# A change to a kernel

A Trainium2 kernel in raw Bass. Each change is traced through the code before it is run; then its result is given, and at the end why.

## The inputs

From the reference program:

~~~python
D_MODEL = 1024
BATCH = 1
SEQ = 256
DEPTH = 2
HEAD_DIM = 64
N_FOX = 6
N_DSA = 5
N_SB = 5
N_IDX_HEADS = 8
IDX_DIM = 64
TOPK_MAX = 256
N_MEM = 256
N_CA_HEADS = 4
CA_HEAD_DIM = 128
D_FF = 2816
ROPE_THETA = 10000.0
Q_BLOCK = 128
NORM_EPS = 1e-6
N_BRANCH = 3
HALF_STEP = 0.5
FGATE_BIAS_OFFSET = 3.0
FOX_W = N_FOX * HEAD_DIM
DSA_W = N_DSA * HEAD_DIM
SB_W = N_SB * HEAD_DIM
CA_W = N_CA_HEADS * CA_HEAD_DIM
IN_SPLITS = (3 * FOX_W, N_FOX, 3 * DSA_W, N_IDX_HEADS * IDX_DIM, IDX_DIM, N_IDX_HEADS, 3 * SB_W, N_BRANCH * D_MODEL)
D_IN = 3 * FOX_W + N_FOX + 3 * DSA_W + N_IDX_HEADS * IDX_DIM + IDX_DIM + N_IDX_HEADS + 3 * SB_W + N_BRANCH * D_MODEL
MIX_WIDTH = D_MODEL
SSD_HEADS = 8
SSD_HEAD_DIM = 64
SSD_INNER = SSD_HEADS * SSD_HEAD_DIM
SSD_GROUPS = 2
SSD_STATE = 128
SSD_CONV = 4
SSD_CHUNK = 256
SSD_XBC = SSD_INNER + 2 * SSD_GROUPS * SSD_STATE
SC_HEADS = 4
SC_HEAD_DIM = 64
SC_WIDTH = SC_HEADS * SC_HEAD_DIM
SC_CONV = 3
NSA_HEADS = 4
NSA_HEAD_DIM = 64
def setup_inputs(seed=0):
    out = dict(first_inputs(seed))
    for name, value in second_inputs(seed + 1).items():
        if name != "x":
            out[name + "_2"] = value
    return out
def setup_inputs(seed=0):
    import zlib
    import numpy as np
    out = dict(_drawn_inputs(seed))
    spreads = {}
    factors = {'ca_norm': 6.855,
     'mem_norm': 6.093,
     'ssd_d_2': 5.052,
     'ssd_norm_w_2': 3.205,
     'cmp_k_pos_2': 64.0,
     'cmp_v_pos_2': 28.475,
     'ffn_norm_w_2': 3.147,
     'ffn_conv_b_2': 3.199,
     'final_norm_w_2': 8.691,
     'ffn2_norm': 3.374}
    for name, (base, spread) in spreads.items():
        noise = np.random.default_rng([zlib.crc32(name.encode()), seed]).standard_normal(out[name].shape)
        drawn = base * np.exp(spread * noise) if base else spread * noise
        out[name] = jnp.asarray(drawn.astype(out[name].dtype))
    for name, factor in factors.items():
        out[name] = (out[name] * factor).astype(out[name].dtype)
    return out
~~~

## The kernel

This version passes the check below. Parts that the changes do not touch are left out, as marked.

~~~python
import numpy as np
import concourse.bass as bass
from concourse import mybir
import itertools
from contextlib import ExitStack
F32 = mybir.dt.float32
I32 = mybir.dt.int32
ALU = mybir.AluOpType
ACT = mybir.ActivationFunctionType
AX = mybir.AxisListType
P = 128
D = 1024
S = 256
# ... lines 14 to 26 left out
N_J = 11
# ... lines 28 to 50 left out
def constants():
# ... lines 52 to 60 left out
    inv1 = np.power(np.float32(10000.0), -np.arange(half, dtype=np.float32) * np.float32(2.0 / HD)).astype(np.float32)
    inv2 = (np.float32(1.0) / np.power(np.float32(10000.0), np.arange(half, dtype=np.float32) / np.float32(half))).astype(np.float32)
# ... lines 63 to 114 left out
def build(nc, io, out, plan, found):
    const_at, _ = constants()
    n_const = sum(w for _, w in const_at.values())
    ctx = ExitStack()
    with ctx:
# ... lines 120 to 146 left out
        bank = [ctx.enter_context(nc.psum_tensor(f"bank{i}", [P, 512], F32)) for i in range(8)]
        def K(name, a=0, b=None):
            o, w = const_at[name]
            return consts[:, o + a:o + (w if b is None else b)]
# ... lines 151 to 173 left out
        zS, lS, lbS, LS = (cw(N_SB, TRI) for _ in range(4))
# ... lines 175 to 180 left out
        nsc, npT = cw(T, 2 * NSA_H, S), cw(2 * NSA_H, TRI)
        sx = work[:, T * 2 * NSA_H * S:T * 2 * NSA_H * S + 8 * S].rearrange("p (a b) -> p a b", b=S)
        ca = Carve(arena)
        fqT, fkT, dqT, dkT, iqT, ikT, sqT, skT = (ca(k, S) for k in (3, 3, 3, 3, 4, 1, 3, 3))
        V_F, V_FF, V_D = 0, FOX_W, FOX_W + N_FOX
        V_IW = V_D + DSA_W
        V_S = V_IW + N_IDX
        vtok = ca(T, V_S + SB_W)
        oT = ca(C, S)
        xr = ca(2, S)
        ca = Carve(arena)
        cqT, ckT, cv, coT = ca(CA_H, S), ca(CA_H, S), ca(T, CA_W), ca(CA_H, S)
        ca = Carve(arena)
        zT, xbc, scm = ca(4, S), ca(8, S), ca(6, S)
        nqT, kvT, ksT, kwT = ca(2, S), ca(1, S), ca(1, S), ca(1, S)
        vtok2 = ca(T, 148)
        cmpX = ca(CMP_BLOCK, N_CMP)
        yT = ca(C, S)
        pcT = ca(NSA_H, S)
        xr2 = ca(2, S)
        hid, kcT, vcs = ca(2, 16), ca(16), ca(64)
        g3 = gates[:, :, :].rearrange("p a b -> p (a b)")
        cg = Carve(g3)
        mT, cbT, xdt, zE = cg(SSD_H, TRI), cg(2, TRI), cg(T, SSD_W), cg(4, S)
        cg = Carve(g3)
        x_in = cg(T, D)
        Tg = g3[:, 0:N_J * 4 * P].rearrange("p (j i s) -> p j i s", i=4, s=P)
        ca = Carve(arena)
        sums = [ca(4, 512) for _ in range(3)]
        mem_rows, mem_sq = ca(T, D), ca(T, D)
        ang = mem_sq.rearrange("p t (f s) -> p t f s", s=S)[:, :, 0:2, :]
        trn = mem_sq.rearrange("p t (f s) -> p t f s", s=S)[:, :, 2:4, :]
        posf = ca(S)
        Th = work[:, 22 * S:22 * S + 2048].rearrange("p (i c s) -> p i c s", i=4, s=P)
        snaps = [t_[:, :, :].rearrange("p a b -> p (a b)").rearrange("p (i s) -> p i s", s=P) for t_ in (dmask, topw)]
        cg = Carve(g3)
        final_gain, out_rows = cg(D), cg(T, D)
        cs_ = Carve(small)
        ms, rstd, nhalf = cs_(2), cs_(2), cs_(2)
        ms2, rstd2, gg = cs_(2), cs_(2), cs_(C)
        mem_ss, mem_ms, mem_rstd = cs_(2), cs_(2), cs_(2)
        smax, ssum, mx8 = cs_(8), cs_(8), cs_(8)
        lf, lfn, lf2, lf3, cq = (cs_(T, 8) for _ in range(5))
        g12, g12e = cs_(T, 12), cs_(T, 12)
        cmpS = cs_(T, NSA_H, 16)
        anegs = cs_(8)
        hidE = cs_(2, N_CMP)
        BC2_DMAS, VEC2_DMAS = 7, 24
        sem = {name: ctx.enter_context(nc.semaphore(name)) for name in (
            [f"weights_in{r}" for r in range(RING)]
            + ["ident_in", "x_in0", "x_in1", "consts_in",
               "rows1_in", "rows2_in", "bcast_in",
               "positions_in", "mem_in",
               "down_used",
               "acc_done",
               "up_done",
               "proj_done",
               "gate_done",
               "cmp_done",
               "attn_done",
               "pt_done",
               "dve_released",
               "act_released",
               "gu_ready",
               "x_ready",
               "xg_ready",
               "sq_done",
               "sums_ready",
               "mean_summed",
# ... lines 250 to 256 stand in the diff
               "gate_sigmoid",
               "gate_ready",
               "mem_squared", "mem_rstd_done", "mem_scaled", "mem_ready", "memg_ready",
               "softplus_in", "softplus_out",
               "exp_in", "exp_out",
               "sigmoid_in", "sigmoid_out",
               "operand_ready",
               "pool_ready",
               "sin_in", "sin_out",
               "final_in", "out_ready", "out_stored"])}
        where = {}
        seen_at = {}
        def seen(engine, kind):
            i = seen_at.get((engine, kind), 0)
            seen_at[engine, kind] = i + 1
            return bank[where[kind][i]]
        def whole(name, o, count):
            return [(name, i, [(o + P * i, P)]) for i in range(count)]
        UP1 = (whole("fq", O_FQ, 3) + whole("fk", O_FK, 3) + whole("iq", O_IQ, 4)
               + [("ik", 0, [(O_IK, HD), (O_IK, HD)])] + whole("dq", O_DQ, 2) + whole("dk", O_DK, 2)
               + [("dsq", 2, [(O_DQ + 2 * P, HD), (O_SQ + 2 * P, HD)]),
                  ("dsk", 2, [(O_DK + 2 * P, HD), (O_SK + 2 * P, HD)])]
               + whole("sq", O_SQ, 2) + whole("sk", O_SK, 2))
        DEST1 = dict(fq=fqT, fk=fkT, iq=iqT, ik=ikT, dq=dqT, dk=dkT, sq=sqT, sk=skT, dsq=dqT, dsk=dkT)
        ROPED1 = dict(iq=P, ik=P, dq=P, dk=P, dsq=HD, dsk=HD)
        ROPED2 = dict(kv=HD, nq=P, kw=P)
        TOK1 = [[(O_FV, 256, V_F)],
                [(O_FV + 256, P + N_FOX, V_F + 256), (O_IW, N_IDX, V_IW)],
                [(O_DV, 160, V_D)], [(O_DV + 160, 160, V_D + 160)],
                [(O_SV, 160, V_S)], [(O_SV + 160, 160, V_S + 160)]]
        Z2, X2, S2, Q2 = whole("z", Z_Z, 4), whole("xbc", Z_X, 8), whole("sc", Z_SC, 6), whole("nq", Z_Q, 2)
        KV2, KW2 = ("kv", 0, [(Z_KC, P)]), ("kw", 0, [(Z_KS, HD), (Z_KW, HD)])
        SLOTS2A = [S2[0:2], S2[2:4], [KV2, KW2], Q2, X2[0:2]]
        SLOTS2B = [X2[2:4]]
        SLOTS2C = [X2[4:6], X2[6:8], S2[4:6]]
        SLOTS2Z = [Z2[0:2], Z2[2:4]]
        OUT2 = (4, 5, 6, 7, 0, 1, 2, 3)
        TOK2 = [(Z_DT, 8, 0), (Z_VS, HD, 8), (Z_VW, HD, 8 + HD), (Z_NG, 12, 8 + 2 * HD)]
        EARLY = 4
        EARLY_S = 3
        N_F = D_FF // P
        SETS = ((4, 2, 3), (5, 6, 7))
        PASS = ((0,), (1, 2), (3, 4), (5, 6), (7, 8), (9, 10))
        DOWN_P = (("P1", 0, 0), ("P6", 0, 1), ("P7", 1, 0), ("P4", 1, 1), ("P5", 2, 0), ("P3", 2, 1), ("P2", 3, 0))
        def gain(name, l, c=0):
            i = ("ffn1", "mix", "ca", "mem", "ffn2").index(name)
            return gains[:, 16 * i + 8 * l + c:16 * i + 8 * l + c + 1]
        def gain2(l, at, c=0):
            return vecs2[:, l, at + c:at + c + 1]
        def pairs(seq):
            return [seq[i:i + 2] for i in range(0, len(seq), 2)]
        def tile_parts(tiles):
            parts = []
            for j, (_, _, cols) in enumerate(tiles):
                a = j * P
                for o, w in cols:
                    parts.append((a, o, w))
                    a += w
            return parts
        def tok_parts(cols):
            parts, a = [], 0
            for o, w, _ in cols:
                parts.append((a, o, w))
                a += w
            return parts
        def blocks_up(r):
            w = ring[r][:, :].rearrange("p (c n) -> p c n", n=S)
            return w[:, 0:4, 0:P], w[:, 4:8, 0:P], w[:, 0:4, P:S], w[:, 4:8, P:S]
        def blocks_down(r, js):
            w = ring[r][:, :].rearrange("p (j k d n) -> p j k d n", k=2, d=2, n=S)
            return w[:, 0:js, 0, 0, :], w[:, 0:js, 1, 0, :], w[:, 0:js, 0, 1, :], w[:, 0:js, 1, 1, :]
        def sums_of(i, n_, js):
            return [sums[i % 3][:, k, 0:js * n_].rearrange("p (j n) -> p j n", n=n_) for k in range(4)]
        sum_slots = []
# ... lines 331 to 333 left out
        class Loader:
# ... lines 335 to 370 left out
            def ffn_s(self, w_gu, w_down, l):
                for f in range(N_F):
                    self.cols(w_gu, l, [(0, f * P, P), (P, f * P + D_FF, P)],
                              ("up_done", 2) if f < EARLY_S else ("product_done", 7))
                for half in range(2):
                    for js in PASS:
                        last = js == PASS[-1]
                        r = self.slot(("acc_done", 4) if last else ("down_used", 1))
                        v = ring[r][:, :].rearrange("p (c d n) -> p c d n", d=2, n=S)
                        rows_ = w_down[l, 2 * P * js[0]:2 * P * (js[-1] + 1), :].rearrange("(c p) n -> p c n", p=P)
                        for d in range(2):
                            a = 512 * d + S * half
                            self.sp.dma_start(v[:, 0:2 * len(js), d, :], rows_[:, :, a:a + S])\
                                .then_inc(sem[f"weights_in{r}"], 16)
        @block.sync
        def _(sp):
# ... lines 387 to 394 left out
            for l in range(DEPTH):
                ld.ffn_s(io["ffn1_w_gu"], io["ffn1_w_down"], l)
# ... lines 397 to 422 left out
                ld.ffn_s(io["ffn2_w_gu"], io["ffn2_w_down"], l)
# ... lines 424 to 451 left out
        class Slots:
            def __init__(self, n):
                self.n, self.g = n, 0
            def next(self, loads):
# ... lines 456 to 458 left out
                self.r, self.loaded = r, (name, self.n(name, 16 * loads))
                return ring[r][:, :], (sem[name], self.loaded[1])
# ... lines 461 to 465 left out
        def _(pe):
# ... lines 467 to 514 left out
            class Down:
# ... lines 516 to 525 left out
                def load(self, s):
                    view, loaded = slots.next(2 if self.rows(2 * s + 1) < P else 1)
                    pe.wait_ge(*loaded)
# ... lines 529 to 557 left out
            def ffn(ff):
                n_f = -(-ff // P)
                base = n.value("gu_ready")
                for f in range(n_f):
                    width = min(P, ff - f * P)
                    view, loaded = slots.next(2)
                    view = view.rearrange("p (c n) -> p c n", n=S)
                    pe.wait_ge(*loaded)
# ... lines 566 to 574 left out
            def proj(tiles_all):
                for i, tiles in enumerate(pairs(tiles_all)):
                    view, loaded = slots.next(len(tile_parts(tiles)))
                    view = view.rearrange("p (c n) -> p c n", n=S)
                    pe.wait_ge(*loaded)
# ... lines 580 to 586 left out
            def tokens(loads, width, src, kind="proj_done", releaser="dve_released"):
                view, loaded = slots.next(loads)
                view = view.rearrange("p (c n) -> p c n", n=S)
                pe.wait_ge(*loaded)
# ... lines 591 to 593 left out
            def gate_tiles(count):
                for _ in range(count // 2):
                    view, loaded = slots.next(1)
                    view = view.rearrange("p (c n) -> p c n", n=S)
                    pe.wait_ge(*loaded)
# ... lines 599 to 611 left out
            def turn_into_bank():
                i = turns[0]
                turns[0] += 1
                if i >= 2:
                    pe.wait_ge(sem["turn_kept"], i - 1)
                return bank[i % 2]
            def mem_turn(f):
                if 14 <= f < 18:
# ... lines 620 to 627 left out
                    mm.then_inc(sem["turn_done"], 1)
            def vec_turn(f):
                if f in (16, 18):
# ... lines 631 to 635 left out
                    mm.then_inc(sem["turn_done"], 1)
            def ffn_s(between=None):
                gu0 = n.value("gu_ready")
                for f in range(EARLY_S):
                    view, loaded = slots.next(2)
                    view = view.rearrange("p (c n) -> p c n", n=S)
                    pe.wait_ge(*loaded)
                    for half in range(2):
                        b = free("up_done", "gu_ready" if half else "dve_released")
                        up(b, view, half * P, P, xg, first=(f == 0 and half == 0)).then_inc(sem["up_done"], 1)
                        norm_step(2 * f + half)
                pe.wait_ge(sem["t_ready"], n("t_ready"))
                for f in range(EARLY_S, N_F):
                    slots.next(2)
                    a11, a12, a21, a22 = blocks_up(slots.r)
                    i = len(sum_slots)
                    s1, s2, s3, s4 = sums_of(i, P, 4)
                    ra, rb, rc = (bank[k][:, 0:P] for k in SETS[f % 2])
                    b11, b12, b21, b22 = hT[:, 0:4, 0:P], hT[:, 0:4, P:S], hT[:, 4:8, 0:P], hT[:, 4:8, P:S]
                    t1, t2, t3, t4 = (Th[:, k, :, :] for k in range(4))
                    pe.wait_ge(sem["sums_made"], i + 1)
                    pe.wait_ge(sem["gu_ready"], gu0 + f - 1)
                    snap0 = n.value("snapped")
                    for a, b_, out_, snap, start in ((a11, b11, ra, 0, True), (s1, t1, rc, 0, True), (s2, t2, ra, 1, False),
                                                     (s4, b22, rc, 2, False), (s3, t3, ra, 3, False),
                                                     (a12, b21, rb, 0, True), (a22, t4, ra, 4, False)):
                        if snap:
                            pe.wait_ge(sem["snapped"], snap0 + snap)
                        for c in range(4):
                            mm = pe.matmul(out_, a[:, c, :], b_[:, c, :], start=(start and c == 0), stop=(c == 3),
                                           skip_group_check=True)
                        mm.then_inc(sem["product_done"], 1)
                    n("snapped", 4)
                    sum_slots.append((slots.loaded, ("product_done", n("product_done", 7)), (slots.r, None)))
                    if between:
                        between(f)
                down_s(gu0)
                banks.all_free()
                n("gu_ready", gu0 + N_F - n.value("gu_ready"))
                chunk_order[0] = (4, 5, 0, 1, 6, 7, 2, 3)
            def down_s(gu0):
                tg0 = n.value("tg_ready")
                for half in range(2):
                    if half == 0:
                        pe.wait_ge(sem["gu_ready"], gu0 + N_F - 1)
                    for js in PASS:
                        slots.next(2)
                        a11, a12, a21, a22 = blocks_down(slots.r, len(js))
                        i = len(sum_slots)
                        s1, s2, s3, s4 = sums_of(i, S, len(js))
                        pe.wait_ge(sem["sums_made"], i + 1)
                        if half == 0:
                            pe.wait_ge(sem["tg_ready"], tg0 + js[-1] + 1)
                        stat = dict(P1=a11, P2=a12, P3=s4, P4=a22, P5=s1, P6=s2, P7=s3)
                        def product(name, where_, part, k):
                            j = js[k]
                            moving = dict(P1=guT[:, 2 * j, 0:P], P2=guT[:, 2 * j + 1, 0:P], P3=guT[:, 2 * j + 1, P:S],
                                          P4=Tg[:, j, 3, :], P5=Tg[:, j, 0, :], P6=Tg[:, j, 1, :], P7=Tg[:, j, 2, :])[name]
                            for m in range(2):
                                mm = pe.matmul(bank[4 * half + where_][:, S * part + P * m:S * part + P * (m + 1)],
                                               stat[name][:, k, P * m:P * (m + 1)], moving,
                                               start=(j == 0 and part == 0 and m == 0), stop=(j == N_J - 1),
                                               skip_group_check=True)
                            return mm
                        if js != PASS[-1]:
                            for k in range(len(js)):
# ... lines 702 to 705 left out
                        else:
                            for name, where_, part in DOWN_P:
                                for k in range(len(js)):
# ... lines 709 to 712 left out
                        sum_slots.append((slots.loaded, done, (slots.r, len(js))))
                n("tg_ready", N_J)
            def two_banks(groups, products):
                bs = [free("attn_done") for _ in groups]
# ... lines 717 to 736 left out
            def attention1():
# ... lines 738 to 813 left out
                for m in range(C):
                    if m % 2 == 0:
                        view, loaded = slots.next(10)
                        view = view.rearrange("p (m k n) -> p m k n", m=2, k=C)
                        pe.wait_ge(*loaded)
# ... lines 819 to 823 left out
                    two = [free("proj_done") for _ in range(2)]
# ... lines 825 to 833 left out
            def memory():
                pe.wait_ge(sem["memg_ready"], n("memg_ready"))
                for j in range(2):
                    view, loaded = slots.next(1)
                    view = view.rearrange("p (c n) -> p c n", n=S)
                    pe.wait_ge(*loaded)
# ... lines 840 to 845 left out
                for j in range(2):
                    view, loaded = slots.next(1)
                    view = view.rearrange("p (c n) -> p c n", n=S)
                    pe.wait_ge(*loaded)
# ... lines 850 to 880 left out
            def mixer2():
                def tiles_of(slots_, kind="proj_done", releaser="dve_released"):
                    for tiles in slots_:
                        view, loaded = slots.next(len(tile_parts(tiles)))
                        view = view.rearrange("p (c n) -> p c n", n=S)
                        pe.wait_ge(*loaded)
                        for j, (name, i, _) in enumerate(tiles):
# ... lines 888 to 895 left out
                def pair_heads(products):
                    bs = [free("attn_done") for _ in range(2)]
# ... lines 898 to 924 left out
                for half in range(2):
                    view, loaded = slots.next(2)
                    view = view.rearrange("p (j n) -> p j n", n=P)
                    pe.wait_ge(*loaded)
# ... lines 929 to 954 left out
                bs = [free("attn_done") for _ in range(2)]
# ... lines 956 to 1029 left out
            for l in range(DEPTH):
                ffn_s(mem_turn if l == 0 else None)
# ... lines 1032 to 1034 left out
                for cols in TOK1:
                    tokens(len(cols), sum(w for _, w, _ in cols), hT)
                attention1()
                memory()
                ffn_s(vec_turn if l == 0 else None)
# ... lines 1040 to 1054 left out
        def _(act):
# ... lines 1056 to 1066 left out
            def gate_tiles(first, count):
                for j in range(first, first + count):
# ... lines 1069 to 1082 left out
            def turn_halves(tiles, roped, xr_):
                for name, _, _ in tiles:
# ... lines 1085 to 1096 left out
            def not_read(tiles):
                n("proj_done", tiles)
                for _ in range(tiles):
# ... lines 1100 to 1112 left out
            def ffn_s(between=None):
                def sigmoid(f):
                    act.wait_ge(sem["gate_ready"], n("gate_ready"))
                    act.activation(e4[:, f % 4, :], a4[:, f % 4, :], ACT.Sigmoid).then_inc(sem["gate_sigmoid"], 1)
                for f in range(EARLY_S):
                    sigmoid(f)
                    n("up_done", 2)
                    seen("act", "up_done")
                    seen("act", "up_done")
                for f in range(EARLY_S, N_F):
                    ra, _, rc = (bank[k][:, 0:P] for k in SETS[f % 2])
                    keep = snaps[f % 2]
                    p0 = n.value("product_done")
                    for k, (product, src) in enumerate(((1, ra), (2, rc), (3, ra), (5, ra))):
                        if k == 3 and f > EARLY_S:
                            sigmoid(f - 1)
                        act.wait_ge(sem["product_done"], p0 + product)
                        act.activation(keep[:, k, :], src, ACT.Copy).then_inc(sem["snapped"], 1)
                    n("product_done", 7)
                    if between:
                        between(f)
                sigmoid(N_F - 1)
# ... lines 1135 to 1188 left out
            for l in range(DEPTH):
                ffn_s(mem_squares if l == 0 else None)
# ... lines 1191 to 1217 left out
                for c in range(C):
                    ins = act.activation(memG[:, c, :], memN[:, c, :], ACT.Copy, scale=gain("mem", l, c))
                ins.then_inc(sem["memg_ready"], 1)
                norm()
                for t in range(T):
                    exps(csc[:, t, :, :])
                for j in range(2):
                    for t in range(T):
                        act.wait_ge(sem["gate_done"], n("gate_done"))
                        act.activation(cv[:, t, 2 * P * j:2 * P * (j + 1)], seen("act", "gate_done")[:, 0:2 * P],
                                       ACT.Copy).then_inc(sem["act_released"], 1)
                turned(cpT, CA_H, T * S)
                norm()
                ffn_s()
                norm((2, 0, 3, 1), two=(l == DEPTH - 1))
            for l in range(DEPTH):
                turn_halves(itertools.chain(*SLOTS2A), ROPED2, xr2)
                act.wait_ge(sem["keys_turned"], n("keys_turned"))
                act.activation(ksT[HD:P, 0, :], ksT[0:HD, 0, :], ACT.Copy)
                act.activation(kwT[0:HD, 0, :], kwT[HD:P, 0, :], ACT.Copy).then_inc(sem["keys_doubled"], 1)
                not_read(T + 2 + 6)
                sigmoids((g12[:, :, :], 1.0))
                softplus(lf3[:, :, :], lf3[:, :, :])
                exps(anegs[:, :])
                exps(nsc[:, 0, :, 0:P])
                sigmoids((hidE[:, :, :], 2.0 * float(np.sqrt(2.0 / np.pi))))
                exps(mT[:, :, :])
                exps(nsc[:, 1, :, :])
                act.wait_ge(sem["sigmoid_in"], n("sigmoid_in"))
                act.activation(sx[:, :, :], xbc[:, :, :], ACT.Sigmoid).then_inc(sem["sigmoid_out"], 1)
                exps(cmpS[:, :, :, 0:N_CMP])
                for i in range(4):
                    act.wait_ge(sem["gate_done"], n("gate_done"))
                    b = seen("act", "gate_done")
                    act.activation(zT[:, i, :], b[:, 0:S], ACT.Copy)
                    act.activation(zE[:, i, :], b[:, 0:S], ACT.Sigmoid).then_inc(sem["act_released"], 1)
                for t in range(T):
                    act.wait_ge(sem["pt_done"], n("pt_done"))
                    act.activation(pcT[0:N_CMP, :, t * P:(t + 1) * P],
                                   seen("act", "pt_done")[0:N_CMP, :].rearrange("p (h q) -> p h q", q=P), ACT.Copy)\
                       .then_inc(sem["act_released"], 1)
                turned(npT, 2 * NSA_H, TRI)
                norm()
                if l == DEPTH - 1:
                    load(final_gain, io["final_norm_w_2"].partition_broadcast(P), "final_in")
                ffn2()
                norm()
        @block.gpsimd
        def _(pool):
            n = Counts()
            def power(dst, src, w, done="rstd_done"):
                pool.wait_ge(sem["ms_done"], n("ms_done"))
                pool.tensor_tensor(dst, src, nhalf[:, 0:1].to_broadcast([P, w]), ALU.pow).then_inc(sem[done], 1)
            pool.memset(nhalf[:, :], -0.5)
            pool.memset(rows1[:, :], 0.0)
            pool.memset(rows2[:, :, :, :], 0.0)
            pool.memset(lf[:, :, :], 0.0)
            pool.memset(lf3[:, :, :], 0.0)
            pool.drain().then_inc(sem["pool_ready"], 1)
            pool.wait_ge(sem["weights_in2"], 32)
            pool.dma_start(mem_rows[:, :, :], io["mem"][0].rearrange("(t p) d -> p t d", p=P))\
                .then_inc(sem["mem_in"], 16)
            def turned_sums(js):
                for j in js:
                    pool.wait_ge(sem["gu_ready"], n("gu_ready", 2))
                    b11, b12, b21, b22 = guT[:, 2 * j, 0:P], guT[:, 2 * j, P:S], guT[:, 2 * j + 1, 0:P], guT[:, 2 * j + 1, P:S]
                    t1, t2, t3, t4 = (Tg[:, j, k, :] for k in range(4))
                    pool.tensor_tensor(t1, b12, b11, ALU.subtract)
                    pool.tensor_tensor(t3, b22, b12, ALU.subtract)
                    pool.drain()
# ... lines 1288 to 1302 stand in the diff
                power(rstd[:, :], ms[:, :], 2)
                power(rstd[:, :], ms[:, :], 2)
                n("gu_ready", 22)
                power(rstd[:, :], ms[:, :], 2)
        @block.vector
        def _(v):
            n = Counts()
            def ts(out_, in_, s1, s2, op0, op1=None):
                if op1 is None:
                    return v.tensor_scalar(out_, in_, s1, None, op0=op0)
                return v.tensor_scalar(out_, in_, s1, s2, op0=op0, op1=op1)
            def tt(out_, a, b, op):
                return v.tensor_tensor(out_, a, b, op)
            def stt(out_, in0, s, in1, op0, op1):
                return v.scalar_tensor_tensor(out_, in0, s, in1, op0=op0, op1=op1)
            def flat(a):
                return a.rearrange("p a b -> p (a b)")
            def spread(w):
                return rbc[:, :].unsqueeze(1).to_broadcast([P, w, S])
            def boundary(kind, gained, scale=1.0):
                def add_squares(k):
                    v.wait_ge(sem["sq_done"], n("sq_done"))
                    if k:
                        tt(hT[:, 0:2, :], hT[:, 0:2, :], hT[:, 2 * k:2 * k + 2, :], ALU.add)
                        v.drain()
                for k in range(4):
                    xs = xT[:, 2 * k:2 * k + 2, :]
                    b = bank[4 + k][:, :].rearrange("p (c s) -> p c s", s=S)
                    v.wait_ge(sem["acc_done"], n("acc_done"))
                    if kind == "turned":
                        ins = v.tensor_copy(xs, b)
                    else:
                        ins = stt(xs, b, scale, xs, ALU.mult, ALU.add)
                    ins.then_inc(sem["x_ready"], 1)
                    if kind == "last":
                        v.drain().then_inc(sem["xg_ready"], 1)
                    else:
                        v.drain()
                        ts(xg[:, 2 * k, :], xT[:, 2 * k, :], gained(2 * k), None, ALU.mult)
                        ts(xg[:, 2 * k + 1, :], xT[:, 2 * k + 1, :], gained(2 * k + 1), None, ALU.mult)\
                            .then_inc(sem["xg_ready"], 1)
                    if k:
                        add_squares(k - 1)
                add_squares(3)
                tt(hT[:, 0, :], hT[:, 0, :], hT[:, 1, :], ALU.add).then_inc(sem["sums_ready"], 1)
            def two_factors():
                row_means()
                v.wait_ge(sem["rstd_done"], n("rstd_done", 1 + 4 * DEPTH))
                tt(rstd2[:, :], rstd[:, :], rstd[:, :], ALU.mult)
                v.drain()
                tt(rstd2[:, :], rstd2[:, :], bank[4][:, T:2 * T], ALU.mult)
                v.drain()
                ts(ms[:, :], rstd2[:, :], 1.0 / D, EPS, ALU.mult, ALU.add).then_inc(sem["ms_done"], 1)
                v.wait_ge(sem["rstd_done"], n("rstd_done"))
                tt(rstd2[:, :], rstd[:, :], ms2[:, :], ALU.mult).then_inc(sem["rstd2_done"], 1)
                v.wait_ge(sem["rstd_spread"], n("rstd_spread"))
                v.tensor_copy(topw[:, 0, :], bank[5][:, 0:S])
                v.tensor_copy(rbc[:, :], bank[5][:, S:2 * S])
                v.drain()
            def row_means():
                v.wait_ge(sem["mean_summed"], n("mean_summed"))
                ts(ms[:, :], bank[4][:, 0:T], 1.0 / D, EPS, ALU.mult, ALU.add).then_inc(sem["ms_done"], 1)
            def row_factors():
                row_means()
                v.wait_ge(sem["rstd_spread"], n("rstd_spread"))
                v.tensor_copy(rbc[:, :], bank[5][:, 0:S])
                v.drain()
            def normed(factors=row_factors):
                factors()
                for k in range(2):
                    tt(hT[:, 4 * k:4 * k + 4, :], xg[:, 4 * k:4 * k + 4, :], spread(4), ALU.mult)\
                        .then_inc(sem["h_ready"], 1)
            MAGIC = 1.5 * 2.0 ** 23
            TWO_PI = 2.0 * np.pi
            C1 = 6.28125
            C2 = float(np.float32(np.round((TWO_PI - C1) * 2 ** 22) / 2 ** 22))
            C3 = float(np.float32(TWO_PI - C1 - C2))
            def rope_angles(part):
                if part == 0:
                    v.wait_ge(sem["positions_in"], 16)
                    v.wait_ge(sem["consts_in"], 16)
                    v.tensor_copy(posf, posi[:, :])
                    v.drain()
                    for f in range(2):
                        ts(ang[:, 0, f, :], posf, K("inv1"), None, ALU.mult)
                        ts(ang[:, 1, f, :], K("pos2"), K("inv2"), None, ALU.mult)
                    v.drain()
                    return
                b, f = (part - 1) // 2, (part - 1) % 2
                a_, t_ = ang[:, b, f, :], trn[:, b, f, :]
                ts(t_, a_, 1.0 / TWO_PI, (0.25, 0.0)[f], ALU.mult, ALU.add)
                v.drain()
                ts(t_, t_, MAGIC, None, ALU.add)
                v.drain()
                ts(t_, t_, MAGIC, None, ALU.subtract)
                v.drain()
                for c_ in (C1, C2, C3):
                    stt(a_, t_, -c_, a_, ALU.mult, ALU.add)
                    v.drain()
                if f == 0:
                    ts(a_, a_, float(np.pi / 2), None, ALU.add)
                    v.drain()
                ts(a_, a_, 3.1415925, -3.1415925, ALU.min, ALU.max)
                v.drain()
                if part == 4:
                    v.drain().then_inc(sem["sin_in"], 1)
            def mem_work(f):
                if f == 8:
                    v.wait_ge(sem["mem_squared"], n("mem_squared", T))
                    ts(mem_ms[:, :], mem_ss[:, :], 1.0 / D, EPS, ALU.mult, ALU.add).then_inc(sem["ms_done"], 1)
                if f in (10, 11):
                    t = f - 10
                    if t == 0:
                        v.wait_ge(sem["mem_rstd_done"], n("mem_rstd_done"))
                    ins = ts(mem_rows[:, t, :], mem_rows[:, t, :], mem_rstd[:, t:t + 1], None, ALU.mult)
                    if t == T - 1:
                        ins.then_inc(sem["mem_scaled"], 1)
                if 14 <= f < 18:
                    k = f - 14
                    v.wait_ge(sem["turn_done"], n("turn_done"))
                    v.tensor_copy(memN[:, 2 * k:2 * k + 2, :], bank[k % 2][:, :].rearrange("p (c s) -> p c s", s=S))\
                        .then_inc(sem["turn_kept"], 1)
                    if k == 3:
                        v.drain().then_inc(sem["mem_ready"], 1)
            def vec_turn(f):
                if f in (16, 18):
                    l, a = (f - 16) // 2, 0
                    v.wait_ge(sem["turn_done"], n("turn_done"))
                    for g, k in enumerate((66, 88, 88, CMP_BLOCK)):
                        ins = v.tensor_copy(vecs2[:, l, a:a + k], bank[l][:, g * P:g * P + k])
                        a += k
                    ins.then_inc(sem["turn_kept"], 1)
                    v.drain()
            made = [0]
            def make_sums():
                i = made[0]
                made[0] += 1
                loaded, _, (r, js) = sum_slots[i]
                if i >= 3:
                    v.wait_ge(sem[sum_slots[i - 3][1][0]], sum_slots[i - 3][1][1])
# ... lines 1443 to 1451 stand in the diff
            def ffn_s(between=None):
                def early(f):
                    j = f % 4
                    v.wait_ge(sem["up_done"], n("up_done"))
                    tt(a4[:, j, :], seen("dve", "up_done")[:, 0:S], rbc[:, :], ALU.mult)\
                        .then_inc(sem["dve_released"], 1)
                    v.drain().then_inc(sem["gate_ready"], 1)
                    v.wait_ge(sem["up_done"], n("up_done"))
                    tt(b4[:, j, :], seen("dve", "up_done")[:, 0:S], rbc[:, :], ALU.mult)
                    v.wait_ge(sem["gate_sigmoid"], n("gate_sigmoid"))
                    tt(a4[:, j, :], a4[:, j, :], e4[:, j, :], ALU.mult)
                    v.drain()
                    tt(guT[:, f, :], a4[:, j, :], b4[:, j, :], ALU.mult).then_inc(sem["gu_ready"], 1)
                row_factors()
                early(0)
                for k in range(2):
                    tt(hT[:, 4 * k:4 * k + 4, :], xg[:, 4 * k:4 * k + 4, :], spread(4), ALU.mult)
                v.drain()
                b11, b12, b21, b22 = hT[:, 0:4, 0:P], hT[:, 0:4, P:S], hT[:, 4:8, 0:P], hT[:, 4:8, P:S]
                t1, t2, t3, t4 = (Th[:, k, :, :] for k in range(4))
                tt(t1, b12, b11, ALU.subtract)
                tt(t3, b22, b12, ALU.subtract)
                v.drain()
                tt(t2, b22, t1, ALU.subtract)
                v.drain()
                tt(t4, b21, t2, ALU.subtract).then_inc(sem["t_ready"], 1)
                make_sums()
                early(1)
                make_sums()
                early(2)
                for f in range(EARLY_S, N_F):
                    j = f % 4
                    ra, rb, rc = (bank[k][:, 0:P] for k in SETS[f % 2])
                    keep = snaps[f % 2]
                    p0, k0 = n.value("product_done"), n.value("snapped")
                    v.wait_ge(sem["snapped"], k0 + 3)
                    v.wait_ge(sem["product_done"], p0 + 4)
                    tt(a4[:, j, P:S], keep[:, 2, :], rc, ALU.add)
                    v.wait_ge(sem["product_done"], p0 + 6)
                    tt(a4[:, j, 0:P], keep[:, 0, :], rb, ALU.add).then_inc(sem["gate_ready"], 1)
                    make_sums()
                    v.wait_ge(sem["snapped"], k0 + 4)
                    tt(b4[:, j, P:S], keep[:, 3, :], keep[:, 1, :], ALU.add)
                    v.wait_ge(sem["gate_sigmoid"], n("gate_sigmoid"))
                    tt(a4[:, j, :], a4[:, j, :], e4[:, j, :], ALU.mult)
                    v.drain()
                    tt(guT[:, f, P:S], a4[:, j, P:S], b4[:, j, P:S], ALU.mult)
                    v.wait_ge(sem["product_done"], p0 + 7)
                    tt(guT[:, f, 0:P], a4[:, j, 0:P], ra, ALU.mult).then_inc(sem["gu_ready"], 1)
                    n("product_done", 7)
                    n("snapped", 4)
                    if between:
                        between(f)
            def boundary_s(kind, gained, scale, rope=False):
                def add_squares(k):
                    v.wait_ge(sem["sq_done"], n("sq_done"))
                    for first in {0: (2, 0), 2: (), 3: (3,), 1: (1,)}[k]:
                        if first:
                            tt(hT[:, 0:2, :], hT[:, 0:2, :], hT[:, 2 * first:2 * first + 2, :], ALU.add)
                            if kind == "two":
                                q = (a4, b4)[first // 2][:, 2 * (first % 2):2 * (first % 2) + 2, :]
                                tt(a4[:, 0:2, :], a4[:, 0:2, :], q, ALU.add)
                            v.drain()
                def half(p):
                    def product(where_, part):
                        return bank[4 * p + where_][:, S * part:S * (part + 1)].rearrange("p (m s) -> p m s", s=P)
                    p1, p6, p7, p4, p5, p3, p2 = (product(w, part) for _, w, part in DOWN_P)
                    u2, u3 = e4[:, 0:2, 0:P], e4[:, 2:4, 0:P]
                    lo, hi = xT[:, 2 * p:2 * p + 2, :], xT[:, 4 + 2 * p:6 + 2 * p, :]
# ... lines 1521 to 1548 left out
                for i in range(2, len(PASS) + 2):
# ... lines 1550 to 1557 left out
                for i in range(len(PASS) + 3, 2 * len(PASS)):
# ... lines 1559 to 1610 left out
            def proj(tiles_all, roped, place, blk, xr_):
                for k, (name, i, _) in enumerate(tiles_all):
# ... lines 1613 to 1626 left out
            def softmax_a(p, m, h_n, w):
                v.tensor_reduce(m, p, axis=AX.X, op=ALU.max)
                v.drain()
                tt(p, p, m.unsqueeze(2).to_broadcast([P, h_n, w]), ALU.subtract).then_inc(sem["exp_in"], 1)
# ... lines 1631 to 1636 left out
            def outputs(dst, count, last_rows=(0, P)):
                for i in range(count):
                    v.wait_ge(sem["attn_done"], n("attn_done"))
                    b = seen("dve", "attn_done")
                    p0, p1 = last_rows if i == count - 1 else (0, P)
# ... lines 1642 to 1651 left out
            def mixer1(l):
                normed()
                proj(UP1, ROPED1, place1, 0, xr)
                for cols in TOK1:
                    for t in range(T):
# ... lines 1657 to 1659 left out
                        for _, w, c in cols:
# ... lines 1661 to 1678 left out
                stt(lb_, z_, 0.0, l_, ALU.min, ALU.subtract)
                v.drain()
                tt(L_, lb_, z_, ALU.subtract)
# ... lines 1682 to 1685 left out
                tt(lf[:, :, 0:N_FOX], lf2[:, :, 0:N_FOX], lf3[:, :, 0:N_FOX], ALU.subtract)
# ... lines 1687 to 1733 left out
                for t in range(T):
                    s_ = topw[:, t, 0:P * (t + 1)]
                    for _ in range(TOPK // 8):
# ... lines 1737 to 1802 left out
            def mixer2(l):
# ... lines 1804 to 1830 left out
                def tiles_of(slots_):
                    for name, i, _ in itertools.chain(*slots_):
# ... lines 1833 to 1890 left out
                for h in range(SSD_H):
                    v.wait_ge(sem["attn_done"], n("attn_done"))
                    b = seen("dve", "attn_done")
                    stt(mT[:, h, 0:S], b[:, 0:S], cq[:, 0, h:h + 1], K("causal_t", 0, S), ALU.subtract, ALU.add)
                    stt(mT[:, h, S:TRI], b[:, P:S], cq[:, 1, h:h + 1], K("causal_t", S, TRI), ALU.subtract, ALU.add)\
# ... lines 1896 to 2004 left out
            for l in range(DEPTH):
                ffn_s(mem_work if l == 0 else None)
# ... lines 2007 to 2013 left out
                ffn_s(vec_turn if l == 0 else None)
# ... lines 2015 to 2040 left out
def kernel(**inputs):
# ... lines 2042 to 2048 left out
    for _ in range(2):
# ... lines 2050 to 2058 left out
~~~

## The check

Each version is built for the chip and then run in the instruction-level simulator with its race detector on. The run must end, and the outputs must be finite and agree with the reference within bounds. A version can fail by a data race, a semaphore race, a deadlock, NaN or inf, wrong values, a read of memory that it has not written, or a refusal by the build. The simulator fills memory that was never written with NaN and refuses most reads of bytes that still belong to an earlier tile. The race detector takes semaphore waits and drains, with what follows from them, as order. Queue order serves between TensorE's matmuls and transposes, except in the row-tile case below; on another engine it does not order a compute instruction's write after an earlier compute instruction's read, whatever the distance. It also counts as data races, when nothing orders them, two engines on one PSUM bank and 32-partition quadrant, reads included; two matmuls from different row tiles of one tiling mode into one bank and quadrant; and two Pool instructions in which different Q7 cores both read or both write the same 16 partitions, the cores being counted from each operand's start partition. A wait on an engine's compute instruction covers its earlier compute instructions. Most reads of SBUF or PSUM bytes last written under another tensor's name are refused, padding included.

## Change 1, to the kernel above

~~~diff
--- before.py
+++ after.py
@@ -250,7 +250,7 @@
                "ms_done",
                "rstd_done",
                "rstd_spread",
-               "sums_made", "product_done", "snapped", "t_ready", "tg_ready", "turn_done", "turn_kept",
+               "sums_made", "sums_begun", "product_done", "snapped", "t_ready", "tg_ready", "turn_done", "turn_kept",
                "halves_turned", "turned_used", "keys_turned", "keys_doubled",
                "rstd2_done", "up_moved",
                "h_ready",
@@ -1288,15 +1288,34 @@
                     pool.tensor_tensor(t2, b22, t1, ALU.subtract)
                     pool.drain()
                     pool.tensor_tensor(t4, b21, t2, ALU.subtract).then_inc(sem["tg_ready"], 1)
+            begun = [0]
+            def begin_sums(count):
+                for _ in range(count):
+                    i = begun[0]
+                    begun[0] += 1
+                    loaded, _, (r, js) = sum_slots[i]
+                    if i >= 3:
+                        pool.wait_ge(sem[sum_slots[i - 3][1][0]], sum_slots[i - 3][1][1])
+                    pool.wait_ge(sem[loaded[0]], loaded[1])
+                    a11, a12, a21, a22 = blocks_up(r) if js is None else blocks_down(r, js)
+                    s1, s2, s3, s4 = sums_of(i, P, 4) if js is None else sums_of(i, S, js)
+                    pool.tensor_tensor(s1, a21, a22, ALU.add)
+                    pool.tensor_tensor(s3, a11, a21, ALU.subtract).then_inc(sem["sums_begun"], 1)
+            def ffn_s(memory_too=False):
+                begin_sums(3)
+                for j in range(N_J):
+                    if j == 4 and memory_too:
+                        power(mem_rstd[:, :], mem_ms[:, :], 2, "mem_rstd_done")
+                    turned_sums((j,))
+                    if j >= 2:
+                        begin_sums(2 if j < N_J - 1 else 1)
+                begin_sums(2 * len(PASS) - 1)
             for l in range(DEPTH):
                 power(rstd[:, :], ms[:, :], 2)
-                turned_sums(range(4))
-                if l == 0:
-                    power(mem_rstd[:, :], mem_ms[:, :], 2, "mem_rstd_done")
-                turned_sums(range(4, N_J))
+                ffn_s(l == 0)
                 for _ in range(3):
                     power(rstd[:, :], ms[:, :], 2)
-                turned_sums(range(N_J))
+                ffn_s()
             power(rstd[:, :], ms[:, :], 2)
             power(ms2[:, :], ms[:, :], 2)
             for _ in range(DEPTH):
@@ -1443,9 +1462,7 @@
                 v.wait_ge(sem[loaded[0]], loaded[1])
                 a11, a12, a21, a22 = blocks_up(r) if js is None else blocks_down(r, js)
                 s1, s2, s3, s4 = sums_of(i, P, 4) if js is None else sums_of(i, S, js)
-                tt(s1, a21, a22, ALU.add)
-                tt(s3, a11, a21, ALU.subtract)
-                v.drain()
+                v.wait_ge(sem["sums_begun"], i + 1)
                 tt(s2, s1, a11, ALU.subtract)
                 v.drain()
                 tt(s4, a12, s2, ALU.subtract).then_inc(sem["sums_made"], 1)
~~~

### Trace

1. The diff, hunk by hunk.
 - Semaphore list: a new name, `sums_begun`.
 - Pool, new helper: `begin_sums(count)` writes s1 and s3 of `sums[i % 3]` from a ring slot. It waits on an earlier slot's release and on the load, then increments `sums_begun`.
 - Pool, new `ffn_s(memory_too)`: it interleaves `begin_sums` with `turned_sums((j,))` and, at j == 4, the `mem_rstd` power.
 - Pool main loop: the three `turned_sums` ranges become `ffn_s(l == 0)` and `ffn_s()`.
 - Vector `make_sums`: the two `tt` lines for s1 and s3 and one `v.drain()` go away, and `v.wait_ge(sem["sums_begun"], i + 1)` comes in.

2. Operands of the new Pool instructions. `begin_sums` reads ring blocks and writes `sums`, which is carved from `arena`. Neither is one of the `bank` PSUM tensors. The Trainium skill's PSUM page says GpSimd cannot touch PSUM, and no `bank` appears in the helper. ADD and subtract `tensor_tensor` are already used by this engine in `turned_sums`, so no new kind of operand arises. Legality closes.

3. Data order for s1 and s3. Does removing the `v.drain()` leave the Vector's `tt(s2, s1, a11, ALU.subtract)` unordered after the write of s1? The increment sits on the s3 instruction, and a wait on an engine's compute instruction covers its earlier compute instructions, so `sums_begun >= i + 1` covers s1 as well. PE's read of s3 goes through `sums_made`, which the Vector raises after that wait. The drain between s2 and s4 stays. Overwriting slot i % 3 waits for `sum_slots[i - 3]`, whose entry is the `product_done` count after the PE's seventh product of that use. The order of these bytes holds.

4. Trip totals. Uses of `sum_slots` per ffn: the PE appends one for f = 3..21, which is 19, and one per pass in `down_s`, which is 2 × 6 = 12, giving 31. Pool: `begin_sums(3)` gives 3; j = 2..9 gives 8 × 2 = 16; j = 10 gives 1; the last line gives 2 * 6 - 1 = 11. The sum is 31. The totals agree, so any trouble would lie in the timing of the begins, not in their number.

5. When Pool may begin each sum, first ffn. `power(rstd...)` comes first and feeds `row_factors`, so it stands ahead of everything. Then `begin_sums(3)` begins indices 0, 1, 2 with no release wait, only load waits, and `sums_begun` becomes 3. Next come the `turned_sums` calls, whose first line is `pool.wait_ge(sem["gu_ready"], n("gu_ready", 2))`:
 - j = 0 waits for 2 and uses guT tiles 0 and 1.
 - j = 1 waits for 4 and uses guT tiles 2 and 3.
 - j = 2 waits for 6 and uses guT tiles 4 and 5.
 The guard `if j >= 2` stands after `turned_sums((j,))`. So no begin follows j = 0 or j = 1. Index 3 is begun only after the j = 2 call, that is after `gu_ready` has reached 6.

6. When the Vector asks for each sum, first ffn. `row_factors`, `early(0)` leaves `gu_ready` at 1. After `t_ready`, `make_sums()` takes index 0 and needs `sums_begun >= 1`. `early(1)` brings `gu_ready` to 2. `make_sums()` takes index 1 and needs 2. `early(2)` brings `gu_ready` to 3. All of these are met by the initial three begins.
 - f = 3: `make_sums()` in the loop body takes index 2 and needs 3, which is met. The body ends with the guT write for f = 3, and `gu_ready` becomes 4.
 - f = 4: the gate sums are formed, `gate_ready` rises, then `make_sums()` takes index 3 and needs `sums_begun >= 4`. The guT writes for f = 4 stand after this call in the same instruction stream.

7. Question: can `sums_begun` reach 4 while the Vector stands in the f = 4 trip? Pool has passed j = 0 (2) and j = 1 (4), since `gu_ready` is 4. It then stands in j = 2 at a wait for 6. The only printed increments of `gu_ready` are the Vector's: the last line of `early` and the last `tt` of the loop body. The PE's `n("gu_ready", ...)` lines move a host-side count and raise nothing. To reach 6 the Vector must finish f = 4 and f = 5. To finish f = 4 it must pass the wait for `sums_begun >= 4`, raised only by Pool's fourth `begin_sums` trip, which lies behind the wait for 6. The cycle closes: Vector on Pool at `sums_begun`, Pool on Vector at `gu_ready`.

8. Check of the counting. `Counts` is left out, but its meaning shows in the printed uses: `n("product_done", 7)` advances per f and `p0 + 4` offsets are taken from `n.value`, so the argument is a step and the result cumulative. The Pool's own `n("gu_ready", 22)` for each ffn of its last loop agrees with 2 × 11 per ffn. If Pool's wait were lower than 6, tiles 4 and 5 would be read before they exist, so 6 is the sensible value. The Vector's index comes from `made[0]`, which starts at 0, so index 3 at f = 4 stands.

9. Does another engine break the cycle? PE for index 1 (f = 4) needs `sums_made` 2 and `gu_ready >= gu0 + 3`, both met, so its seven products can finish. For f = 5 it needs `sums_made` 3 and `gu_ready >= 4`, also met. For f = 6 it waits for `sums_made` 4, which the Vector cannot raise. The Scalar engine only snapshots and takes sigmoids. None of these raises `sums_begun` or `gu_ready`.

10. Remaining place: the `mem_rstd` power at j == 4 stands before `turned_sums((4,))`, after `mem_work(8)` would have posted its means. It is never reached.

11. Weighing. No data hazard shows in the printed lines, and the totals match. The circular wait of step 7 is in program order on both engines, so it is met on every schedule, in the first ffn at f = 4. The expected result is a run that stops with the Vector engine at `sums_begun >= 4` and Pool at `gu_ready >= 6`.

Verdict before the run: it deadlocks (chance of passing: 3 in 100).

### Result

The version deadlocked.

~~~text
DeadlockException: Deadlock detected!
simulate(): machine quiescent with 20 timeline(s) still parked — deadlock:
  core 0 I-10001: parked on SemWait { wait: SyncWait { sync_type: semaphore, id: 134, ant_name: Some("product_done"), wait_mode: sem_ge_imm, wait_value: Some(22), wait_reg: None }, receive_overhead_ns: 8 }
  core 0 I-11569: parked on SemWait { wait: SyncWait { sync_type: semaphore, id: 123, ant_name: Some("gu_ready"), wait_mode: sem_ge_imm, wait_value: Some(6), wait_reg: None }, receive_overhead_ns: 35 }
[cut]
~~~

## Trying a fix

Step 7 found it. `product_done` 22 is the Scalar engine's wait for the first product of f = 6, after 21 increments; `gu_ready` 6 is Pool's at j = 2. The Vector's `sums_begun` line must lie in the cut part. Indices 3 and 4 must begin after j = 1.

~~~diff
--- before.py
+++ after.py
@@ -1308,7 +1308,7 @@
                         power(mem_rstd[:, :], mem_ms[:, :], 2, "mem_rstd_done")
                     turned_sums((j,))
-                    if j >= 2:
-                        begin_sums(2 if j < N_J - 1 else 1)
-                begin_sums(2 * len(PASS) - 1)
+                    if 1 <= j < N_J - 1:
+                        begin_sums(2)
+                begin_sums(2 * len(PASS) - 2)
             for l in range(DEPTH):
                 power(rstd[:, :], ms[:, :], 2)
~~~

After j, Pool begins indices 2j+1 and 2j+2, which the Vector asks for at `gu_ready` 2j+2 and 2j+3, before Pool's next wait for 2j+4. The releases these begins need come from products that already have their inputs. The total is 3 + 18 + 10 = 31. The power at j = 4 finds index 8 begun. The left-out boundary calls and loader lines, or a race hidden by the deadlock, remain the risk, a modest one. Chance of passing: 88 in 100.

The patched version passed the check.

The run confirms the schedule and the 31 begins; it was not run on a chip. The patch cures the fault and keeps all of the Pool's share of the sums. "Indices 3 and 4 must begin after j = 1" is too narrow: they must begin before Pool's wait for 6, and after j = 0 would do too. The boundary calls were assumed from left-out lines.

## Why change 1 failed

The rule comes from the code. Before Pool's wait for 2j + 2 can end, the Vector must pass f = 2j + 1, which needs 2j + 1 begins; the failing version has 2j - 1 from j = 2 on. The old kernel had no such cycle because the Vector made s1 and s3 itself. A chip would hang too (not run): the Trainium skill's page on hangs names unsatisfiable semaphore waits as a cause.

The trace in hindsight. The trace's verdict was right, by the real cause. Step 7 decided it, on the counts of steps 5 and 6; those recount correctly, as does the total of 31 in step 4.

Step 10 is false in "after `mem_work(8)` would have posted its means": Pool would come to j == 4 once `gu_ready` is 8, with f = 7 finished, and `mem_work(8)` runs after `gu_ready` 9. Only the `ms_done` wait inside `power` gives the order. With 7 begins by then, f = 8, needing 8, would have blocked as well.

Step 3's "after the PE's seventh product" holds for the up entries; the down entries use `done`, set in left-out lines. Step 8 rested on the left-out `Counts`; the printed waits for 6 and 22 settle it.

Step 2 is false in "ADD and subtract `tensor_tensor` are already used by this engine in `turned_sums`": the printed lines there use `ALU.subtract` alone, so the ADD for s1 is new among the printed Pool instructions. The patched version keeps that ADD and passes, so it is not the fault.

Step 9's "only" is too strong: in the first ffn the Scalar engine also runs `mem_squares` through `between(f)`. Its body is left out, but the printed wait for 22 shows that the engine got past it to f = 6.

To carry over. When part of a loop's work moves to another engine that also waits on that loop's results, tabulate for each of its waits how many items the consumer needs first and how many were begun before it. Matching totals do not rule out a cycle.
